# A change to a kernel

A Trainium2 kernel in Tile for eight cores. Each change is traced through the code before it is run; then its result is given, and at the end why.

## The reference

~~~python
import math
import jax, jax.numpy as jnp
from jax import lax
import numpy as np
D_MODEL = 1024
BATCH = 1
SEQ = 1024
DEPTH = 1
MIX_WIDTH = D_MODEL
ATTN_WIDTH = MIX_WIDTH // 2
POOL_WIDTH = MIX_WIDTH - ATTN_WIDTH
N_DIFF_HEADS = 4
DIFF_HEAD_DIM = ATTN_WIDTH // N_DIFF_HEADS // 2
DIFF_V_DIM = 2 * DIFF_HEAD_DIM
POOL_WINDOWS = (2, 4, 8, 16)
N_POOL_GROUPS = len(POOL_WINDOWS)
POOL_GROUP_DIM = POOL_WIDTH // N_POOL_GROUPS
IN_WIDTH = 3 * ATTN_WIDTH + POOL_WIDTH
FF_MULTIPLE = 256
D_FF = ((8 * D_MODEL + 3 * FF_MULTIPLE - 1) // (3 * FF_MULTIPLE)) * FF_MULTIPLE
Q_BLOCK = 128
NORM_EPS = 1e-5
kernel_name = "hymba_diffattn_multiscale_pool_block"
def rms_norm(x, g):
    xf = x.astype(jnp.float32)
    y = xf * lax.rsqrt(jnp.mean(xf * xf, axis=-1, keepdims=True) + NORM_EPS)
    return (y * g.astype(jnp.float32)).astype(x.dtype)
def lambda_init(layer):
    return 0.8 - 0.6 * math.exp(-0.3 * layer)
def diff_attention(q, k, v, lam):
    seq = q.shape[1]
    scale = DIFF_HEAD_DIM ** -0.5
    q1 = jnp.transpose(q[:, :, :, 0, :], (0, 2, 1, 3)) * scale
    q2 = jnp.transpose(q[:, :, :, 1, :], (0, 2, 1, 3)) * scale
    k1 = jnp.transpose(k[:, :, :, 0, :], (0, 2, 1, 3))
    k2 = jnp.transpose(k[:, :, :, 1, :], (0, 2, 1, 3))
    vh = jnp.transpose(v, (0, 2, 1, 3)).astype(jnp.float32)
    outs = []
    for blk in range(seq // Q_BLOCK):
        start = blk * Q_BLOCK
        end = start + Q_BLOCK
        mask = jnp.arange(end)[None, :] <= (start + jnp.arange(Q_BLOCK))[:, None]
        s1 = jnp.einsum('bhqd,bhkd->bhqk', q1[:, :, start:end], k1[:, :, :end]).astype(jnp.float32)
        s2 = jnp.einsum('bhqd,bhkd->bhqk', q2[:, :, start:end], k2[:, :, :end]).astype(jnp.float32)
        s1 = jnp.where(mask, s1, -jnp.inf)
        s2 = jnp.where(mask, s2, -jnp.inf)
        attn = jax.nn.softmax(s1, axis=-1) - lam * jax.nn.softmax(s2, axis=-1)
        outs.append(jnp.einsum('bhqk,bhkv->bhqv', attn, vh[:, :, :end]))
    o = jnp.concatenate(outs, axis=2)
    return jnp.transpose(o, (0, 2, 1, 3)).astype(v.dtype)
def causal_multiscale_pool(u, pool_w, pool_scale):
    seq = u.shape[1]
    pos_count = (jnp.arange(seq) + 1)[None, :, None]
    ys = []
    for g, w in enumerate(POOL_WINDOWS):
        ug = u[..., g * POOL_GROUP_DIM:(g + 1) * POOL_GROUP_DIM].astype(jnp.float32)
        cs = jnp.cumsum(ug, axis=1)
        prev = jnp.pad(cs, ((0, 0), (w, 0), (0, 0)))[:, :seq]
        count = jnp.minimum(pos_count, w).astype(jnp.float32)
        resid = (cs - prev) / count - ug
        ys.append(jnp.einsum('bsc,cd->bsd', resid, pool_w[g].astype(jnp.float32)))
    y = jnp.concatenate(ys, axis=-1) * pool_scale.astype(jnp.float32)
    return y.astype(u.dtype)
def setup_float32(seed: int = 0) -> dict:
    key = jax.random.key(0)
    ks = jax.random.split(key, 14)
    f32 = jnp.float32
    def nrm(k, shape, fan_in):
        return jax.random.normal(k, shape, f32) * (fan_in ** -0.5)
    def gain(k, shape):
        return 1.0 + 0.02 * jax.random.normal(k, shape, f32)
    return {
        "x": jax.random.normal(ks[0], (BATCH, SEQ, D_MODEL), f32),
        "norm1_g": gain(ks[1], (DEPTH, D_MODEL)),
        "w_in": nrm(ks[2], (DEPTH, D_MODEL, IN_WIDTH), D_MODEL),
        "lam_qk": 0.1 * jax.random.normal(ks[3], (DEPTH, 4, DIFF_HEAD_DIM), f32),
        "subln_g": gain(ks[4], (DEPTH, DIFF_V_DIM)),
        "pool_w": nrm(ks[5], (DEPTH, N_POOL_GROUPS, POOL_GROUP_DIM, POOL_GROUP_DIM), POOL_GROUP_DIM),
        "pool_scale": gain(ks[6], (DEPTH, POOL_WIDTH)),
        "w_out": nrm(ks[7], (DEPTH, MIX_WIDTH, D_MODEL), MIX_WIDTH),
        "norm2_g": gain(ks[8], (DEPTH, D_MODEL)),
        "w_gate": nrm(ks[9], (DEPTH, D_MODEL, D_FF), D_MODEL),
        "w_up": nrm(ks[10], (DEPTH, D_MODEL, D_FF), D_MODEL),
        "w_down": nrm(ks[11], (DEPTH, D_FF, D_MODEL), D_FF),
        "final_g": gain(ks[12], (D_MODEL,)),
    }
def reference_float32(x, norm1_g, w_in, lam_qk, subln_g, pool_w, pool_scale, w_out,
              norm2_g, w_gate, w_up, w_down, final_g):
    bsz, seq, _ = x.shape
    for layer in range(DEPTH):
        lam0 = lambda_init(layer)
        h = rms_norm(x, norm1_g[layer])
        proj = jnp.einsum('bsd,de->bse', h, w_in[layer])
        q = proj[..., :ATTN_WIDTH].reshape(bsz, seq, N_DIFF_HEADS, 2, DIFF_HEAD_DIM)
        k = proj[..., ATTN_WIDTH:2 * ATTN_WIDTH].reshape(bsz, seq, N_DIFF_HEADS, 2, DIFF_HEAD_DIM)
        v = proj[..., 2 * ATTN_WIDTH:3 * ATTN_WIDTH].reshape(bsz, seq, N_DIFF_HEADS, DIFF_V_DIM)
        u = proj[..., 3 * ATTN_WIDTH:]
        lq = lam_qk[layer].astype(jnp.float32)
        lam = (jnp.exp(jnp.sum(lq[0] * lq[1])) - jnp.exp(jnp.sum(lq[2] * lq[3])) + lam0)
        a = diff_attention(q, k, v, lam)
        a = (rms_norm(a, subln_g[layer]) * (1.0 - lam0)).reshape(bsz, seq, ATTN_WIDTH)
        p = causal_multiscale_pool(u, pool_w[layer], pool_scale[layer])
        mixed = jnp.concatenate([a, p], axis=-1)
        x = x + jnp.einsum('bse,ed->bsd', mixed, w_out[layer])
        h2 = rms_norm(x, norm2_g[layer])
        gate = jnp.einsum('bsd,df->bsf', h2, w_gate[layer])
        up = jnp.einsum('bsd,df->bsf', h2, w_up[layer])
        x = x + jnp.einsum('bsf,fd->bsd', jax.nn.silu(gate) * up, w_down[layer])
    return rms_norm(x, final_g)
_drawn_inputs = setup_float32
def setup_float32(seed=0):
    import zlib
    import numpy as np
    out = dict(_drawn_inputs(seed))
    spreads = {}
    factors = {'lam_qk': 8.0, 'subln_g': 5.884, 'pool_scale': 5.288, 'norm2_g': 5.004, 'final_g': 2.894}
    for name, (base, spread) in spreads.items():
        noise = np.random.default_rng([zlib.crc32(name.encode()), seed]).standard_normal(out[name].shape)
        drawn = base * np.exp(spread * noise) if base else spread * noise
        out[name] = __import__('jax').numpy.asarray(drawn.astype(out[name].dtype))
    for name, factor in factors.items():
        out[name] = (out[name] * factor).astype(out[name].dtype)
    return out
def setup_inputs():
    return {k: jnp.asarray(v).astype(jnp.bfloat16) for k, v in setup_float32(0).items()}
def reference(**inputs):
    out = reference_float32(**{k: v.astype(jnp.float32) for k, v in inputs.items()})
    return jax.tree.map(lambda v: v.astype(jnp.bfloat16), out)
~~~

## The kernel

This version passes the check below.

~~~python
import numpy as np
import concourse.bass as bass
from concourse import mybir
from concourse.libnrt import PhysicalAddress, get_dma_mask_from_physical, logical_to_physical_core_id
BF = mybir.dt.bfloat16
F32 = mybir.dt.float32
ACT = mybir.ActivationFunctionType
ALU = mybir.AluOpType
POOL = mybir.EngineType.Pool
GROUPS = [list(range(8))]
NT = 8
KD = 8
FT = 11
EPS = 1e-5
LAM0 = 0.8 - 0.6
ARMS = 256
def input_shard_spec():
    return {
        "w_gate": (None, None, "hbm"),
        "w_up": (None, None, "hbm"),
        "w_down": (None, "hbm", None),
    }
def _phys(arm, rank):
    return logical_to_physical_core_id(
        arm.logical - arm.logical % 8 + rank, arm.node_id_4, trn_type="TRN2")
def _route(arm, rank):
    ph = _phys(arm, rank)
    return PhysicalAddress.from_phys(ph), get_dma_mask_from_physical(arm.pa.phys, ph)
def _pair_send(tc, cc, dst, src, sem):
    for arm in tc.SwitchCoreId([POOL], n=ARMS):
        pa, mask = _route(arm, (arm.logical % 8) ^ 1)
        cc.remote_dma(dst, src, remote_sem=sem, pid=pa.pnc, routing_id=pa.rid, dma_engine_mask=mask)
    cc.wait_inc(sem, 16, acquire=[dst])
def _root_send(tc, cc, dst_of, src, sem, whole):
    for arm in tc.SwitchCoreId([POOL], n=ARMS):
        me = arm.logical % 8
        pa, mask = _route(arm, 0)
        cc.remote_dma(dst_of(me), src, remote_sem=sem, pid=pa.pnc, routing_id=pa.rid, dma_engine_mask=mask)
        if me == 0:
            total = sum(
                bin(get_dma_mask_from_physical(_phys(arm, q), arm.pa.phys)).count("1") for q in range(8))
            cc.wait_inc(sem, total, acquire=[whole])
def kernel(tc, ins, outs):
    nc = tc.nc
    out = outs[0]
    pid = nc.partition_id()
    x = ins["x"]
    w_in = ins["w_in"]
    v = nc.vector
    s = nc.scalar
    pe = nc.tensor
    with tc.sbuf_pool(name="sb", bufs=1) as sb, tc.psum_pool(name="ps", bufs=2) as ps, \
            tc.sbuf_pool(name="wk", bufs=2) as wk:
        recvA = sb.tile([128, 8, 128], BF, name="recvA")
        x2g = sb.tile([128, 2, KD, 128], BF, name="x2g")
        r2 = sb.tile([128, 2, 128], F32, name="r2")
        prec = sb.tile([128, 1024], BF, name="prec")
        xall = sb.tile([128, NT, 1024], BF, name="xall")
        fin = xall[:].rearrange("p a f -> p (a f)").rearrange("p (h a f) -> p h a f", h=2, a=8)
        ident = sb.tile([128, 128], BF, name="ident")
        mask = sb.tile([128, 128], BF, name="mask")
        ones = sb.tile([128, 128], BF, name="ones")
        nc.gpsimd.memset(ident[:], 0.0)
        nc.gpsimd.affine_select(out=ident[:], in_=ident[:], compare_op=ALU.not_equal, fill=1.0,
                                base=0, pattern=[[-1, 128]], channel_multiplier=1)
        nc.gpsimd.memset(mask[:], 0.0)
        nc.gpsimd.affine_select(out=mask[:], in_=mask[:], compare_op=ALU.is_ge, fill=-1e30,
                                base=0, pattern=[[-1, 128]], channel_multiplier=1)
        nc.gpsimd.memset(ones[:], 1.0)
        mhalf = sb.tile([128, 128], F32, name="mhalf")
        nc.gpsimd.memset(mhalf[:], -0.5)
        def rsqrt(dst, src, add_eps):
            n = src.shape[-1]
            if add_eps:
                nc.gpsimd.tensor_scalar(out=src, in0=src, scalar1=EPS, scalar2=None, op0=ALU.add)
            nc.gpsimd.tensor_tensor(out=dst, in0=src, in1=mhalf[:, 0:n], op=ALU.pow)
        icnt_np = np.zeros((8, 4, 128), np.float32)
        for c in range(8):
            for g, w in enumerate((2, 4, 8, 16)):
                icnt_np[c, g] = 1.0 / np.minimum(c * 128 + np.arange(128) + 1, w)
        icnt_dram = nc.inline_tensor(icnt_np.reshape(8, 512), name="icnt_table")
        xt = [xall[:, i, :] for i in range(NT)]
        vecs = sb.tile([21, 128], BF, name="vecs")
        wqkv = sb.tile([128, KD, 256], BF, name="wqkv")
        wu_ = sb.tile([128, KD, 512], BF, name="wu_")
        wo = sb.tile([128, 8, 1024], BF, name="wo")
        wg = sb.tile([128, KD, FT * 128], BF, name="wg")
        wup = sb.tile([128, KD, FT * 128], BF, name="wup")
        wd = sb.tile([128, FT, 1024], BF, name="wd")
        pw = sb.tile([128, 4, 128], BF, name="pw")
        lq = sb.tile([128, 4, 64], BF, name="lq")
        icnt = sb.tile([128, 4, 128], F32, name="icnt")
        gf = sb.tile([128, 1024], BF, name="gf")
        q = nc.sync
        q.dma_start(out=xt[0][:], in_=x[0, 0:128, :])
        s.dma_start(out=vecs[0:8, :], in_=ins["norm1_g"][0].rearrange("(a b) -> a b", b=128))
        s.dma_start(out=vecs[8:16, :], in_=ins["norm2_g"][0].rearrange("(a b) -> a b", b=128))
        s.dma_start(out=vecs[16:20, :], in_=ins["pool_scale"][0].rearrange("(a b) -> a b", b=128))
        s.dma_start(out=vecs[20:21, :], in_=ins["subln_g"][0].rearrange("(a b) -> a b", b=128))
        q.dma_start(out=wqkv[:, :, 0:64], in_=w_in[0, :, bass.ds(pid * 64, 64)].rearrange("(k p) c -> p k c", p=128))
        q.dma_start(out=wqkv[:, :, 64:128], in_=w_in[0, :, bass.ds(pid * 64 + 512, 64)].rearrange("(k p) c -> p k c", p=128))
        q.dma_start(out=wqkv[:, :, 128:256], in_=w_in[0, :, bass.ds((pid // 2) * 128 + 1024, 128)].rearrange("(k p) c -> p k c", p=128))
        for i in range(1, NT):
            q.dma_start(out=xt[i][:], in_=x[0, i * 128:(i + 1) * 128, :])
        q.dma_start(out=lq[:], in_=ins["lam_qk"][0].partition_broadcast(128))
        q.dma_start(out=icnt[:], in_=icnt_dram[bass.ds(pid, 1), :].rearrange("o (g t) -> (o g) t", g=4).partition_broadcast(128))
        q.dma_start(out=pw[:], in_=ins["pool_w"][0].rearrange("g c d -> c g d"))
        q.dma_start(out=wu_[:], in_=w_in[0, :, 1536:2048].rearrange("(k p) c -> p k c", p=128))
        for h in range(4):
            q.dma_start(out=wo[:, 2 * h:2 * h + 2, :], in_=ins["w_out"][0, h * 256:(h + 1) * 256, :].rearrange("(k p) c -> p k c", p=128))
        for c0, c1 in ((0, 384), (384, 768), (768, 1152), (1152, 1408)):
            for wt, src in ((wg, ins["w_gate"]), (wup, ins["w_up"])):
                q.dma_start(out=wt[:, :, c0:c1], in_=src[0, :, c0:c1].rearrange("(k p) c -> p k c", p=128))
        for a, b in ((0, 4), (4, 8), (8, 11)):
            q.dma_start(out=wd[:, a:b, :], in_=ins["w_down"][0, a * 128:b * 128, :].rearrange("(k p) c -> p k c", p=128))
        q.dma_start(out=gf[:], in_=ins["final_g"][:].partition_broadcast(128))
        with tc.collective(replica_groups=GROUPS, sems=6,
                           shared_outs=[recvA[:], x2g[:, 1], r2[:, 1], prec[:], xall[:]]) as cc:
            sA, sX, sR, sP, sF0, sF1 = cc.sems
            vt_ps = ps.tile([128, 21], BF, name="vt_ps", tag="tp")
            pe.transpose(vt_ps[:, 0:21], vecs[0:21, :], ident[0:21, 0:21])
            vt = sb.tile([128, 21], F32, name="vt")
            v.tensor_copy(out=vt[:], in_=vt_ps[:])
            sub_g = sb.tile([128, 1], F32, name="sub_g")
            v.tensor_scalar(out=sub_g[:], in0=vt[:, 20:21], scalar1=1.0 - LAM0, scalar2=None, op0=ALU.mult)
            for k in range(KD):
                v.tensor_scalar(out=wqkv[:, k, :], in0=wqkv[:, k, :], scalar1=vt[:, k:k + 1], scalar2=None, op0=ALU.mult)
            xT = sb.tile([128, KD, 16 + 1024], BF, name="xT")
            v.memset(xT[:, :, 0:16], 0.0)
            nat = sb.tile([128, NT, 384], BF, name="nat")
            nc.gpsimd.memset(nat[:, :, 0:256], 0.0)
            qkT = sb.tile([128, 2, 1024], BF, name="qkT")
            ss = sb.tile([128, NT], F32, name="ss")
            rall = sb.tile([128, 1 + NT], F32, name="rall")
            v.memset(rall[:, 0:1], 0.0)
            lsum = sb.tile([128, NT], F32, name="lsum")
            a_in = sb.tile([128, NT, 128], BF, name="a_in")
            lp = sb.tile([128, 2, 64], F32, name="lp")
            ls = sb.tile([128, 2], F32, name="ls")
            le = sb.tile([128, 2], F32, name="le")
            cs8 = sb.tile([128, 8], F32, name="cs8")
            cs = sb.tile([128, 1], F32, name="cs")
            def lam():
                lqv = lq[:].rearrange("p (a b) c -> p a b c", b=2)
                v.tensor_tensor(out=lp[:], in0=lqv[:, :, 0, :], in1=lqv[:, :, 1, :], op=ALU.mult)
                v.tensor_reduce(out=ls[:], in_=lp[:], axis=mybir.AxisListType.X, op=ALU.add)
                s.activation(out=le[:], in_=ls[:], func=ACT.Exp)
                v.memset(cs8[:], 1.0)
                t = sb.tile([128, 1], F32, name="lamt")
                v.tensor_tensor(out=t[:], in0=le[:, 1:2], in1=le[:, 0:1], op=ALU.subtract)
                v.tensor_scalar(out=cs8[:].rearrange("p (a b) -> p a b", b=2)[:, :, 1],
                                in0=cs8[:].rearrange("p (a b) -> p a b", b=2)[:, :, 1],
                                scalar1=t[:, 0:1], scalar2=LAM0, op0=ALU.mult, op1=ALU.subtract)
                v.tensor_copy(out=cs[:], in_=cs8[:, bass.ds(pid, 1)])
            def front(i):
                tok = slice(16 + i * 128, 16 + (i + 1) * 128)
                junk = wk.tile([128, 1024], BF, name="junk")
                if i in (2, 5):
                    v.scalar_tensor_tensor(out=junk[:], in0=xt[i][:], scalar=1.0 / 1024, in1=xt[i][:],
                                           op0=ALU.mult, op1=ALU.mult, accum_out=ss[:, i:i + 1])
                else:
                    s.activation(out=junk[:], in_=xt[i][:], func=ACT.Square, scale=1.0 / 32, accum_out=ss[:, i:i + 1])
                tp = ps.tile([128, KD, 128], BF, name="tp", tag="tp")
                for k in range(KD):
                    pe.transpose(tp[:, k, :], xt[i][:, k * 128:(k + 1) * 128], ident[:])
                v.tensor_copy(out=xT[:, :, tok], in_=tp[:])
                r = rall[:, 1 + i:2 + i]
                rsqrt(r, ss[:, i:i + 1], True)
                pq = ps.tile([128, 256], F32, name="pq", tag="mm")
                for k in range(KD):
                    pe.matmul(pq[:], lhsT=xT[:, k, tok], rhs=wqkv[:, k, :], start=(k == 0), stop=(k == KD - 1))
                s.activation(out=nat[:, i, 0:256].rearrange("p (a b) -> p a b", b=128)[:, :, 0:64],
                             in_=pq[:, 0:128].rearrange("p (a b) -> p a b", b=64), func=ACT.Copy, scale=r)
                s.activation(out=nat[:, i, 256:384], in_=pq[:, 128:256], func=ACT.Copy, scale=r)
                t2 = ps.tile([128, 2, 128], BF, name="t2", tag="tp")
                for a in range(2):
                    pe.transpose(t2[:, a, :], nat[:, i, a * 128:(a + 1) * 128], ident[:])
                v.tensor_copy(out=qkT[:, :, i * 128:(i + 1) * 128], in_=t2[:])
            st = {}
            def scores(i):
                n = (i + 1) * 128
                S = ps.tile([128, 1024], F32, name="S", tag="S")
                for c0 in range(0, n, 512):
                    c1 = min(n, c0 + 512)
                    diag = c1 == n
                    pe.matmul(S[:, c0:c1], lhsT=qkT[:, 0, i * 128:(i + 1) * 128], rhs=qkT[:, 1, c0:c1],
                              start=True, stop=not diag)
                    if diag:
                        pe.matmul(S[:, n - 128:n], lhsT=ident[:], rhs=mask[:], start=False, stop=True)
                nm = wk.tile([128, 1], F32, name="nm")
                v.reduce_max(out=nm[:], in_=S[:, 0:n], axis=mybir.AxisListType.X)
                v.tensor_scalar(out=nm[:], in0=nm[:], scalar1=-0.125, scalar2=None, op0=ALU.mult)
                P = wk.tile([128, 1024], BF, name="P")
                s.activation(out=P[:, 0:n], in_=S[:, 0:n], func=ACT.Exp, bias=nm[:, 0:1], scale=0.125,
                             accum_out=lsum[:, i:i + 1])
                st[i] = P
            def pv(i):
                n = i + 1
                P = st[i]
                tp = ps.tile([128, KD, 128], BF, name="tpP", tag="tp")
                for j in range(n):
                    pe.transpose(tp[:, j, :], P[:, j * 128:(j + 1) * 128], ident[:])
                PT = wk.tile([128, NT, 128], BF, name="PT")
                v.tensor_copy(out=PT[:, 0:n, :], in_=tp[:, 0:n, :])
                o = ps.tile([128, 128], F32, name="o", tag="mm")
                for j in range(n):
                    pe.matmul(o[:], lhsT=PT[:, j, :], rhs=nat[:, j, 256:384], start=(j == 0), stop=(j == n - 1))
                rl = wk.tile([128, 1], F32, name="rl")
                v.reciprocal(out=rl[:], in_=lsum[:, i:i + 1])
                v.tensor_scalar(out=a_in[:, i, :], in0=o[:], scalar1=rl[:, 0:1], scalar2=cs[:, 0:1],
                                op0=ALU.mult, op1=ALU.mult)
            front(0)
            front(1)
            scores(0)
            lam()
            for i in range(2, NT):
                front(i)
                scores(i - 1)
                pv(i - 2)
            scores(7)
            pv(6)
            pv(7)
            inc = cc.remote_dma_broadcast_einops(recvA[:], a_in[:], remote_sem=sA, rearrange="R p S f -> S p R f")
            cc.wait_inc(sA, inc, acquire=[recvA[:]])
            mixT = sb.tile([128, 8, 128], BF, name="mixT")
            xo = sb.tile([128, KD, 144], BF, name="xo")
            v.tensor_copy(out=xo[:], in_=xT[:, :, bass.ds(pid * 128, 144)])
            ro = sb.tile([128, 2], F32, name="ro")
            v.tensor_copy(out=ro[:], in_=rall[:, bass.ds(pid, 2)])
            dg = sb.tile([128, 2, 128], BF, name="dg")
            for a in range(2):
                v.tensor_scalar(out=dg[:, a, :], in0=ident[:], scalar1=ro[:, a:a + 1], scalar2=None, op0=ALU.mult)
            rb_ps = ps.tile([128, 256], F32, name="rb_ps", tag="mm")
            pe.matmul(rb_ps[:], lhsT=ones[:], rhs=dg[:].rearrange("p a b -> p (a b)"), start=True, stop=True)
            rb = sb.tile([128, 144], F32, name="rb")
            s.copy(out=rb[:], in_=rb_ps[:, 112:256])
            for k in range(KD):
                s.activation(out=wu_[:, k, :], in_=wu_[:, k, :], func=ACT.Copy, scale=vt[:, k:k + 1])
            us = sb.tile([128, 4, 144], F32, name="us")
            for hh in range(2):
                up = ps.tile([128, 2, 144], F32, name="up", tag="mm")
                for g in range(2):
                    gg = hh * 2 + g
                    for k in range(KD):
                        pe.matmul(up[:, g, :], lhsT=wu_[:, k, gg * 128:(gg + 1) * 128], rhs=xo[:, k, :],
                                  start=(k == 0), stop=(k == KD - 1))
                for g in range(2):
                    v.tensor_tensor(out=us[:, hh * 2 + g, :], in0=up[:, g, :], in1=rb[:], op=ALU.mult)
            A = [sb.tile([128, 4 - l, 144], F32, name=f"A{l}") for l in range(4)]
            v.tensor_tensor(out=A[0][:, :, 1:144], in0=us[:, :, 1:144], in1=us[:, :, 0:143], op=ALU.add)
            v.tensor_tensor(out=A[1][:, :, 3:144], in0=A[0][:, 1:, 3:144], in1=A[0][:, 1:, 1:142], op=ALU.add)
            v.tensor_tensor(out=A[2][:, :, 7:144], in0=A[1][:, 1:, 7:144], in1=A[1][:, 1:, 3:140], op=ALU.add)
            v.tensor_tensor(out=A[3][:, :, 15:144], in0=A[2][:, 1:, 15:144], in1=A[2][:, 1:, 7:136], op=ALU.add)
            res = sb.tile([128, 4, 128], F32, name="res")
            for g in range(4):
                v.tensor_tensor(out=res[:, g, :], in0=A[g][:, 0, 16:144], in1=icnt[:, g, :], op=ALU.mult)
            resb = sb.tile([128, 4, 128], BF, name="resb")
            v.tensor_tensor(out=resb[:], in0=res[:], in1=us[:, :, 16:144], op=ALU.subtract)
            pp = ps.tile([128, 4, 128], F32, name="pp", tag="mm")
            for g in range(4):
                pe.matmul(pp[:, g, :], lhsT=pw[:, g, :], rhs=resb[:, g, :], start=True, stop=True)
            for g in range(4):
                s.activation(out=mixT[:, 4 + g, :], in_=pp[:, g, :], func=ACT.Copy, scale=vt[:, 16 + g:17 + g])
            ah = sb.tile([128, 4, 128], F32, name="ah")
            rv = recvA[:].rearrange("p (h s) f -> p h s f", s=2)
            v.tensor_tensor(out=ah[:], in0=rv[:, :, 0, :], in1=rv[:, :, 1, :], op=ALU.add)
            ssh = sb.tile([128, 4], F32, name="ssh")
            an = sb.tile([128, 4, 128], BF, name="an")
            for h in range(4):
                junk = wk.tile([128, 128], BF, name="junkh")
                s.activation(out=junk[:], in_=ah[:, h, :], func=ACT.Square, scale=128.0 ** -0.5, accum_out=ssh[:, h:h + 1])
            rsqrt(ssh[:], ssh[:], True)
            for h in range(4):
                v.tensor_scalar(out=an[:, h, :], in0=ah[:, h, :], scalar1=ssh[:, h:h + 1], scalar2=None, op0=ALU.mult)
            at = ps.tile([128, 4, 128], BF, name="at", tag="tp")
            for h in range(4):
                pe.transpose(at[:, h, :], an[:, h, :], ident[:])
            v.tensor_scalar(out=mixT[:, 0:4, :], in0=at[:], scalar1=sub_g[:, 0:1], scalar2=None, op0=ALU.mult)
            x1T = sb.tile([128, KD, 128], BF, name="x1T")
            sq = sb.tile([128, KD, 128], BF, name="sq")
            xps = ps.tile([128, KD, 128], F32, name="xps", tag="S")
            for dt in range(KD):
                for n_, e in enumerate((4, 5, 6, 7, 0, 1, 2, 3)):
                    pe.matmul(xps[:, dt, :], lhsT=wo[:, e, dt * 128:(dt + 1) * 128], rhs=mixT[:, e, :],
                              start=(n_ == 0), stop=(n_ == 7))
                v.tensor_tensor(out=x1T[:, dt, :], in0=xps[:, dt, :], in1=xo[:, dt, 16:144], op=ALU.add)
                v.tensor_scalar(out=x2g[:, 0, dt, :], in0=x1T[:, dt, :], scalar1=vt[:, 8 + dt:9 + dt], scalar2=None, op0=ALU.mult)
                s.activation(out=sq[:, dt, :], in_=x1T[:, dt, :], func=ACT.Square)
            _pair_send(tc, cc, x2g[:, 1], x2g[:, 0], sX)
            s2 = ps.tile([128, 128], F32, name="s2", tag="mm")
            for dt in range(KD):
                pe.matmul(s2[:], lhsT=ones[:], rhs=sq[:, dt, :], start=(dt == 0), stop=(dt == KD - 1))
            m2 = sb.tile([128, 128], F32, name="m2")
            v.tensor_scalar(out=m2[:], in0=s2[:], scalar1=1.0 / 1024, scalar2=EPS, op0=ALU.mult, op1=ALU.add)
            rsqrt(r2[:, 0], m2[:], False)
            _pair_send(tc, cc, r2[:, 1], r2[:, 0], sR)
            actT = sb.tile([128, FT, 2, 128], BF, name="actT")
            for f in range(FT):
                gu = ps.tile([128, 2, 2, 128], F32, name="gu", tag="mm")
                for a, wt in enumerate((wg, wup)):
                    for k in range(KD):
                        pe.matmul(gu[:, a], lhsT=wt[:, k, f * 128:(f + 1) * 128], rhs=x2g[:, :, k, :],
                                  start=(k == 0), stop=(k == KD - 1))
                gs = wk.tile([128, 2, 2, 128], BF, name="gs")
                for a in range(2):
                    v.tensor_tensor(out=gs[:, a], in0=gu[:, a], in1=r2[:], op=ALU.mult)
                sg = wk.tile([128, 2, 128], BF, name="sg")
                s.activation(out=sg[:], in_=gs[:, 0], func=ACT.Silu)
                v.tensor_tensor(out=actT[:, f], in0=sg[:], in1=gs[:, 1], op=ALU.mult)
            dP = ps.tile([128, 1024], F32, name="dP", tag="S")
            psend = sb.tile([128, 1024], BF, name="psend")
            for c in range(2):
                cs_ = slice(c * 512, (c + 1) * 512)
                for f in range(FT):
                    pe.matmul(dP[:, cs_], lhsT=actT[:, f, 1], rhs=wd[:, f, cs_], start=(f == 0), stop=(f == FT - 1))
                v.tensor_copy(out=psend[:, cs_], in_=dP[:, cs_])
            _pair_send(tc, cc, prec[:], psend[:], sP)
            dO = ps.tile([128, 1024], F32, name="dO", tag="S")
            ssf = sb.tile([128, 2], F32, name="ssf")
            rf = sb.tile([128, 1], F32, name="rf")
            for c in range(2):
                cs_ = slice(c * 512, (c + 1) * 512)
                for f in range(FT):
                    pe.matmul(dO[:, cs_], lhsT=actT[:, f, 0], rhs=wd[:, f, cs_], start=(f == 0), stop=False)
                for j in range(4):
                    dt = c * 4 + j
                    pe.matmul(dO[:, dt * 128:(dt + 1) * 128], lhsT=x1T[:, dt, :], rhs=ident[:], start=False, stop=False)
                pe.matmul(dO[:, cs_], lhsT=ident[:], rhs=prec[:, cs_], start=False, stop=True)
                junk = wk.tile([128, 512], BF, name="junkf")
                s.activation(out=junk[:], in_=dO[:, cs_], func=ACT.Square, scale=1.0 / 32, accum_out=ssf[:, c:c + 1])
            v.tensor_tensor(out=rf[:], in0=ssf[:, 0:1], in1=ssf[:, 1:2], op=ALU.add)
            rsqrt(rf[:], rf[:], True)
            fo = sb.tile([128, 2, 512], BF, name="fo")
            for c, sem in ((0, sF0), (1, sF1)):
                cs_ = slice(c * 512, (c + 1) * 512)
                v.scalar_tensor_tensor(out=fo[:, c, :], in0=dO[:, cs_], scalar=rf[:, 0:1], in1=gf[:, cs_],
                                       op0=ALU.mult, op1=ALU.mult)
                _root_send(tc, cc, lambda me, c=c: fin[:, c, me, :], fo[:, c, :], sem, fin[:, c])
                nc.sync.dma_start(out=out[0].rearrange("(a p) f -> p a f", p=128)[:, :, cs_], in_=fin[:, c])
~~~

## The check

Each version is built for the chip and then run in the instruction-level simulator with its race detector on. The run must end, and the outputs must be finite and agree with the reference within bounds. A version can fail by a data race, a semaphore race, a deadlock, NaN or inf, wrong values, a read of memory that it has not written, or a refusal by the build. The simulator fills memory that was never written with NaN and refuses most reads of bytes that still belong to an earlier tile. Tile gives a tile its slot at its first write; tiles of one tag take their slots in the order in which the code first writes them, while other ready work may be reordered; a deadlock over slots is found when the kernel is built.

## Change 1, to the kernel above

~~~diff
--- before.py
+++ after.py
@@ -56,7 +56,19 @@
         r2 = sb.tile([128, 2, 128], F32, name="r2")
         prec = sb.tile([128, 1024], BF, name="prec")
         xall = sb.tile([128, NT, 1024], BF, name="xall")
-        fin = xall[:].rearrange("p a f -> p (a f)").rearrange("p (h a f) -> p h a f", h=2, a=8)
+        fin = sb.tile([128, 2, 8, 512], BF, name="fin")
+        xflat = xall[:].rearrange("p a f -> p (a f)")
+        used = [0]
+        def late(*shape):
+            n = int(np.prod(shape))
+            ap = xflat[:, used[0]:used[0] + n]
+            used[0] += n
+            assert used[0] <= NT * 1024
+            if len(shape) == 2:
+                return ap.rearrange("p (a b) -> p a b", a=shape[0])
+            if len(shape) == 3:
+                return ap.rearrange("p (a b c) -> p a b c", a=shape[0], b=shape[1])
+            return ap
         ident = sb.tile([128, 128], BF, name="ident")
         mask = sb.tile([128, 128], BF, name="mask")
         ones = sb.tile([128, 128], BF, name="ones")
@@ -90,7 +102,8 @@
         pw = sb.tile([128, 4, 128], BF, name="pw")
         lq = sb.tile([128, 4, 64], BF, name="lq")
         icnt = sb.tile([128, 4, 128], F32, name="icnt")
-        gf = sb.tile([128, 1024], BF, name="gf")
+        gf = late(1024)
+        v.memset(fin[:], 0.0)
         q = nc.sync
         q.dma_start(out=xt[0][:], in_=x[0, 0:128, :])
         s.dma_start(out=vecs[0:8, :], in_=ins["norm1_g"][0].rearrange("(a b) -> a b", b=128))
@@ -113,9 +126,8 @@
                 q.dma_start(out=wt[:, :, c0:c1], in_=src[0, :, c0:c1].rearrange("(k p) c -> p k c", p=128))
         for a, b in ((0, 4), (4, 8), (8, 11)):
             q.dma_start(out=wd[:, a:b, :], in_=ins["w_down"][0, a * 128:b * 128, :].rearrange("(k p) c -> p k c", p=128))
-        q.dma_start(out=gf[:], in_=ins["final_g"][:].partition_broadcast(128))
         with tc.collective(replica_groups=GROUPS, sems=6,
-                           shared_outs=[recvA[:], x2g[:, 1], r2[:, 1], prec[:], xall[:]]) as cc:
+                           shared_outs=[recvA[:], x2g[:, 1], r2[:, 1], prec[:], fin[:]]) as cc:
             sA, sX, sR, sP, sF0, sF1 = cc.sems
             vt_ps = ps.tile([128, 21], BF, name="vt_ps", tag="tp")
             pe.transpose(vt_ps[:, 0:21], vecs[0:21, :], ident[0:21, 0:21])
@@ -152,8 +164,8 @@
                                 in0=cs8[:].rearrange("p (a b) -> p a b", b=2)[:, :, 1],
                                 scalar1=t[:, 0:1], scalar2=LAM0, op0=ALU.mult, op1=ALU.subtract)
                 v.tensor_copy(out=cs[:], in_=cs8[:, bass.ds(pid, 1)])
-            def front(i):
-                tok = slice(16 + i * 128, 16 + (i + 1) * 128)
+            tps, pqs, Ps, PTs = {}, {}, {}, {}
+            def f_tr(i):
                 junk = wk.tile([128, 1024], BF, name="junk")
                 if i in (2, 5):
                     v.scalar_tensor_tensor(out=junk[:], in0=xt[i][:], scalar=1.0 / 1024, in1=xt[i][:],
@@ -163,20 +175,22 @@
                 tp = ps.tile([128, KD, 128], BF, name="tp", tag="tp")
                 for k in range(KD):
                     pe.transpose(tp[:, k, :], xt[i][:, k * 128:(k + 1) * 128], ident[:])
-                v.tensor_copy(out=xT[:, :, tok], in_=tp[:])
+                v.tensor_copy(out=xT[:, :, 16 + i * 128:16 + (i + 1) * 128], in_=tp[:])
+                rsqrt(rall[:, 1 + i:2 + i], ss[:, i:i + 1], True)
+            def f_proj(i):
+                tok = slice(16 + i * 128, 16 + (i + 1) * 128)
                 r = rall[:, 1 + i:2 + i]
-                rsqrt(r, ss[:, i:i + 1], True)
                 pq = ps.tile([128, 256], F32, name="pq", tag="mm")
                 for k in range(KD):
                     pe.matmul(pq[:], lhsT=xT[:, k, tok], rhs=wqkv[:, k, :], start=(k == 0), stop=(k == KD - 1))
                 s.activation(out=nat[:, i, 0:256].rearrange("p (a b) -> p a b", b=128)[:, :, 0:64],
                              in_=pq[:, 0:128].rearrange("p (a b) -> p a b", b=64), func=ACT.Copy, scale=r)
                 s.activation(out=nat[:, i, 256:384], in_=pq[:, 128:256], func=ACT.Copy, scale=r)
+            def f_qk(i):
                 t2 = ps.tile([128, 2, 128], BF, name="t2", tag="tp")
                 for a in range(2):
                     pe.transpose(t2[:, a, :], nat[:, i, a * 128:(a + 1) * 128], ident[:])
                 v.tensor_copy(out=qkT[:, :, i * 128:(i + 1) * 128], in_=t2[:])
-            st = {}
             def scores(i):
                 n = (i + 1) * 128
                 S = ps.tile([128, 1024], F32, name="S", tag="S")
@@ -193,35 +207,43 @@
                 P = wk.tile([128, 1024], BF, name="P")
                 s.activation(out=P[:, 0:n], in_=S[:, 0:n], func=ACT.Exp, bias=nm[:, 0:1], scale=0.125,
                              accum_out=lsum[:, i:i + 1])
-                st[i] = P
-            def pv(i):
+                Ps[i] = P
+            def pv_t(i):
                 n = i + 1
-                P = st[i]
                 tp = ps.tile([128, KD, 128], BF, name="tpP", tag="tp")
                 for j in range(n):
-                    pe.transpose(tp[:, j, :], P[:, j * 128:(j + 1) * 128], ident[:])
+                    pe.transpose(tp[:, j, :], Ps[i][:, j * 128:(j + 1) * 128], ident[:])
                 PT = wk.tile([128, NT, 128], BF, name="PT")
                 v.tensor_copy(out=PT[:, 0:n, :], in_=tp[:, 0:n, :])
+                PTs[i] = PT
+            def pv_m(i):
+                n = i + 1
                 o = ps.tile([128, 128], F32, name="o", tag="mm")
                 for j in range(n):
-                    pe.matmul(o[:], lhsT=PT[:, j, :], rhs=nat[:, j, 256:384], start=(j == 0), stop=(j == n - 1))
+                    pe.matmul(o[:], lhsT=PTs[i][:, j, :], rhs=nat[:, j, 256:384], start=(j == 0), stop=(j == n - 1))
                 rl = wk.tile([128, 1], F32, name="rl")
                 v.reciprocal(out=rl[:], in_=lsum[:, i:i + 1])
                 v.tensor_scalar(out=a_in[:, i, :], in0=o[:], scalar1=rl[:, 0:1], scalar2=cs[:, 0:1],
                                 op0=ALU.mult, op1=ALU.mult)
-            front(0)
-            front(1)
-            scores(0)
-            lam()
-            for i in range(2, NT):
-                front(i)
-                scores(i - 1)
-                pv(i - 2)
-            scores(7)
-            pv(6)
-            pv(7)
+            f_tr(0)
+            for t in range(NT + 5):
+                if t + 1 < NT:
+                    f_tr(t + 1)
+                if 0 <= t - 2 < NT:
+                    scores(t - 2)
+                if t < NT:
+                    f_proj(t)
+                if 0 <= t - 4 < NT:
+                    pv_m(t - 4)
+                if 0 <= t - 1 < NT:
+                    f_qk(t - 1)
+                if 0 <= t - 3 < NT:
+                    pv_t(t - 3)
+                if t == 2:
+                    lam()
             inc = cc.remote_dma_broadcast_einops(recvA[:], a_in[:], remote_sem=sA, rearrange="R p S f -> S p R f")
             cc.wait_inc(sA, inc, acquire=[recvA[:]])
+            q.dma_start(out=gf, in_=ins["final_g"][:].partition_broadcast(128))
             mixT = sb.tile([128, 8, 128], BF, name="mixT")
             xo = sb.tile([128, KD, 144], BF, name="xo")
             v.tensor_copy(out=xo[:], in_=xT[:, :, bass.ds(pid * 128, 144)])
@@ -234,15 +256,16 @@
             pe.matmul(rb_ps[:], lhsT=ones[:], rhs=dg[:].rearrange("p a b -> p (a b)"), start=True, stop=True)
             rb = sb.tile([128, 144], F32, name="rb")
             s.copy(out=rb[:], in_=rb_ps[:, 112:256])
+            xg = sb.tile([128, KD, 144], BF, name="xg")
             for k in range(KD):
-                s.activation(out=wu_[:, k, :], in_=wu_[:, k, :], func=ACT.Copy, scale=vt[:, k:k + 1])
+                v.tensor_scalar(out=xg[:, k, :], in0=xo[:, k, :], scalar1=vt[:, k:k + 1], scalar2=None, op0=ALU.mult)
             us = sb.tile([128, 4, 144], F32, name="us")
             for hh in range(2):
                 up = ps.tile([128, 2, 144], F32, name="up", tag="mm")
                 for g in range(2):
                     gg = hh * 2 + g
                     for k in range(KD):
-                        pe.matmul(up[:, g, :], lhsT=wu_[:, k, gg * 128:(gg + 1) * 128], rhs=xo[:, k, :],
+                        pe.matmul(up[:, g, :], lhsT=wu_[:, k, gg * 128:(gg + 1) * 128], rhs=xg[:, k, :],
                                   start=(k == 0), stop=(k == KD - 1))
                 for g in range(2):
                     v.tensor_tensor(out=us[:, hh * 2 + g, :], in0=up[:, g, :], in1=rb[:], op=ALU.mult)
@@ -254,7 +277,7 @@
             res = sb.tile([128, 4, 128], F32, name="res")
             for g in range(4):
                 v.tensor_tensor(out=res[:, g, :], in0=A[g][:, 0, 16:144], in1=icnt[:, g, :], op=ALU.mult)
-            resb = sb.tile([128, 4, 128], BF, name="resb")
+            resb = late(4, 128)
             v.tensor_tensor(out=resb[:], in0=res[:], in1=us[:, :, 16:144], op=ALU.subtract)
             pp = ps.tile([128, 4, 128], F32, name="pp", tag="mm")
             for g in range(4):
@@ -265,7 +288,7 @@
             rv = recvA[:].rearrange("p (h s) f -> p h s f", s=2)
             v.tensor_tensor(out=ah[:], in0=rv[:, :, 0, :], in1=rv[:, :, 1, :], op=ALU.add)
             ssh = sb.tile([128, 4], F32, name="ssh")
-            an = sb.tile([128, 4, 128], BF, name="an")
+            an = late(4, 128)
             for h in range(4):
                 junk = wk.tile([128, 128], BF, name="junkh")
                 s.activation(out=junk[:], in_=ah[:, h, :], func=ACT.Square, scale=128.0 ** -0.5, accum_out=ssh[:, h:h + 1])
@@ -276,8 +299,8 @@
             for h in range(4):
                 pe.transpose(at[:, h, :], an[:, h, :], ident[:])
             v.tensor_scalar(out=mixT[:, 0:4, :], in0=at[:], scalar1=sub_g[:, 0:1], scalar2=None, op0=ALU.mult)
-            x1T = sb.tile([128, KD, 128], BF, name="x1T")
-            sq = sb.tile([128, KD, 128], BF, name="sq")
+            x1T = late(KD, 128)
+            sq = late(KD, 128)
             xps = ps.tile([128, KD, 128], F32, name="xps", tag="S")
             for dt in range(KD):
                 for n_, e in enumerate((4, 5, 6, 7, 0, 1, 2, 3)):
@@ -294,7 +317,7 @@
             v.tensor_scalar(out=m2[:], in0=s2[:], scalar1=1.0 / 1024, scalar2=EPS, op0=ALU.mult, op1=ALU.add)
             rsqrt(r2[:, 0], m2[:], False)
             _pair_send(tc, cc, r2[:, 1], r2[:, 0], sR)
-            actT = sb.tile([128, FT, 2, 128], BF, name="actT")
+            actT = late(FT, 2, 128)
             for f in range(FT):
                 gu = ps.tile([128, 2, 2, 128], F32, name="gu", tag="mm")
                 for a, wt in enumerate((wg, wup)):
@@ -308,13 +331,13 @@
                 s.activation(out=sg[:], in_=gs[:, 0], func=ACT.Silu)
                 v.tensor_tensor(out=actT[:, f], in0=sg[:], in1=gs[:, 1], op=ALU.mult)
             dP = ps.tile([128, 1024], F32, name="dP", tag="S")
-            psend = sb.tile([128, 1024], BF, name="psend")
+            psend = sq.rearrange("p a b -> p (a b)")
             for c in range(2):
                 cs_ = slice(c * 512, (c + 1) * 512)
                 for f in range(FT):
                     pe.matmul(dP[:, cs_], lhsT=actT[:, f, 1], rhs=wd[:, f, cs_], start=(f == 0), stop=(f == FT - 1))
                 v.tensor_copy(out=psend[:, cs_], in_=dP[:, cs_])
-            _pair_send(tc, cc, prec[:], psend[:], sP)
+            _pair_send(tc, cc, prec[:], psend, sP)
             dO = ps.tile([128, 1024], F32, name="dO", tag="S")
             ssf = sb.tile([128, 2], F32, name="ssf")
             rf = sb.tile([128, 1], F32, name="rf")
@@ -330,7 +353,7 @@
                 s.activation(out=junk[:], in_=dO[:, cs_], func=ACT.Square, scale=1.0 / 32, accum_out=ssf[:, c:c + 1])
             v.tensor_tensor(out=rf[:], in0=ssf[:, 0:1], in1=ssf[:, 1:2], op=ALU.add)
             rsqrt(rf[:], rf[:], True)
-            fo = sb.tile([128, 2, 512], BF, name="fo")
+            fo = late(2, 512)
             for c, sem in ((0, sF0), (1, sF1)):
                 cs_ = slice(c * 512, (c + 1) * 512)
                 v.scalar_tensor_tensor(out=fo[:, c, :], in0=dO[:, cs_], scalar=rf[:, 0:1], in1=gf[:, cs_],
~~~

### Trace

**Step 1. The hunks, in order.**
- `fin` becomes its own tile of 2·8·512·2 = 16384 B; `xflat` and `late` hand out successive ranges of `xall`.
- `gf` becomes `late(1024)`; `v.memset(fin[:], 0.0)` is added.
- The early `gf` load goes; `fin[:]` replaces `xall[:]` in `shared_outs`.
- `front` splits into `f_tr`, `f_proj`, `f_qk`, and `pv` into `pv_t`, `pv_m`. Tags tp, mm, S, P and PT are touched.
- A skewed loop over `t` replaces the driver; the `gf` load follows the `sA` wait.
- `xg` is new, 8·144·2 = 2304 B; `wu_` is no longer scaled.
- `resb`, `an`, `x1T`, `sq`, `actT` and `fo` become `late` ranges; `psend` is a view of `sq`.

**Step 2. Ranges of `late`.** In elements: gf 0–1024, resb 1024–1536, an 1536–2048, x1T 2048–3072, sq 3072–4096, actT 11·2·128 = 2816 giving 4096–6912, fo 6912–7936. The assertion limit is 8192, so it holds. The ranges are disjoint apart from psend on sq. Shapes of length 2 and 3 get their rearrangement, and `actT[:, f, 1]` is a [128,128] slice with unit step. Every range starts at an even byte, which the Trainium skill's SBUF page asks of bf16.

**Step 3. SBUF space.** Removed are gf 2048, resb 1024, an 1024, x1T 2048, sq 2048, actT 5632, psend 2048 and fo 2048, which is 17920 B. Added are fin 16384 and xg 2304, which is 18688 B. The growth is 768 B. The total needs adding, because the weights are large.
- Tiles ahead of the collective: recvA 2048, x2g 4096, r2 1024, prec 2048, xall 16384, fin 16384, ident/mask/ones 768, mhalf 512, vecs 256, wqkv 4096, wu_ 8192, wo 16384, wg/wup/wd 67584, pw 1024, lq 512, icnt 2048: 143360.
- vt 96, sub_g 32, xT 16640, nat 6144, qkT 4096, ss/rall/lsum 128, a_in 2048, lp 512, ls/le/cs8/cs/lamt 160: 29856, running 173216.
- mixT 2048, xo 2304, xg 2304, ro 32, dg 512, rb 576, us 2304, A 5760, res 2048, ah 2048, ssh 32, m2 512, ssf/rf 64: 20544, running 193760.
- wk, twice: junk 2048, nm 32, P 2048, PT 2048, rl 32, junkh 256, gs 1024, sg 512, junkf 1024 = 9024, so 18048. The total is 211808.

The Trainium skill's SBUF page leaves about 208 KiB, 212992 B, after the descriptor scratch. About 1184 B remain. The sum fits, with little margin for any allocation not printed.

**Step 4. PSUM.** tp is 2048 B, mm 2048 B, S 4096 B, two slots each: 2+2+4 = 8 banks, as before.

**Step 5. The skewed loop, data order.** Before the loop `f_tr(0)` runs.
- t=0: f_tr(1), f_proj(0). The latter reads xT of tile 0 and rall[:,1], both written by f_tr(0).
- t=1: f_tr(2), f_proj(1), f_qk(0), reading nat[0] from t=0.
- t=2: f_tr(3), scores(0), f_proj(2), f_qk(1), lam. scores(0) reads qkT tile 0, written at t=1.
- t=3: scores(1) reads qkT 0–1 (f_qk(1) ran at t=2), then f_qk(2), pv_t(0) on P(0).
- t=4: scores(2), pv_m(0): PT(0) from t=3, lsum[:,0] from t=2, cs from lam at t=2.
- t=7: no f_tr(8); scores(5), f_proj(7), pv_m(3), f_qk(6), pv_t(4).
- t=9: scores(7) reads qkT 0–7, f_qk(7) having run at t=8. pv_t(7) is at t=10, pv_m(7) at t=11, and t=12 is empty.

All eight a_in tiles are written before the broadcast. `lam` has a local `t`, so the loop counter is untouched.

**Step 6. Can slots close a cycle?** P(i+2) is first written at t=i+4; P(i) is last read by pv_t(i) at t=i+3. PT(i+2) is written at t=i+5; PT(i) is last read by pv_m(i) at t=i+4. Hence two slots suffice. In tp, each of tp, t2 and tpP is evacuated by a `v.tensor_copy` inside the same function. pq is drained by two ACT copies, and o by the a_in write. S is consumed by reduce_max and Exp within `scores`. Each release comes earlier in code than the write that needs the slot, so the code order itself is a valid order. While both are live, pq and o sit in different mm slots, hence different banks; in this loop no two open accumulation groups share a zero region.

**Step 7. Are the reused xall bytes still being read?** The readers of `xall` are the PE transposes and Square or `scalar_tensor_tensor` in f_tr, ending with f_tr(7) at t=6. Their new writers are local instructions on the same tile, so the write-after-read is tracked. The `gf` DMA covers xt[0], whose readers end with f_tr(0), and it is traced later. fo crosses xt[6] and xt[7], which are long consumed.

No remote write now lands in xall, because `fin` has its own bytes. Thus a faster peer cannot overwrite this core's x1T, actT or fo.

**Step 8. psend over sq.** sq is read by the eight `s2` matmuls; psend is written after dP, whose actT depends on r2, which depends on s2. The order is real data flow on top of overlap tracking. psend is then only read by `_pair_send`.

**Step 9. Who writes fin before it is read?** On cores 1–7 nothing arrives, yet `nc.sync.dma_start(... in_=fin[:, c])` reads it. `v.memset(fin[:], 0.0)` covers all 8192 elements, so the read is of written bytes. On core 0 all eight senders write `fin[:, c, me, :]`, and `cc.wait_inc(sem, total, acquire=[whole])` precedes the output DMA. c=0 and c=1 use disjoint halves and separate semaphores.

**Step 10. Can a peer's write to core 0 meet its memset?** The memset is ahead of the collective, and `fin[:]` is listed in `shared_outs`. The ready protocol is not printed. A second path exists anyway: a peer's root send follows its wait on `sA`, which needs core 0's a_in broadcast. Those a_in writes are VectorE instructions after the memset, and the page gives that queue as strict FIFO.

**Step 11. gf and xg.** gf is loaded inside the collective on `nc.sync` and first read at the final `scalar_tensor_tensor`; overlap tracking on the same range of `xall` carries the dependency. Folding norm1_g into xg rather than wu_ gives the same products, with rounding on the other operand. xg covers all 144 columns, and `rb` still scales. The per-partition F32 scalar and SBUF operands are legal on VectorE.

**Step 12. Weighing.** No fault was found. The riskiest new access is the remote write and final read of `fin`, closed by the memset, `shared_outs` and the acquire. The residual risk is the SBUF margin of about 1,200 B, which would show as a build refusal. The forecast is that it will pass.

Verdict before the run: it passes the check (chance of passing: 83 in 100).

### Result

The version passed the check.

## Why change 1 passed

A near version gave wrong values:

~~~text
AssertionError: relative error 9.999800e-01 > 2e-2
assert 0.9999799829723425 < 0.02
~~~

From that version to this one:

~~~diff
--- before.py
+++ after.py
@@ -127,5 +127,4 @@
         for a, b in ((0, 4), (4, 8), (8, 11)):
             q.dma_start(out=wd[:, a:b, :], in_=ins["w_down"][0, a * 128:b * 128, :].rearrange("(k p) c -> p k c", p=128))
-        q.dma_start(out=gf, in_=ins["final_g"][:].partition_broadcast(128))
         with tc.collective(replica_groups=GROUPS, sems=6,
                            shared_outs=[recvA[:], x2g[:, 1], r2[:, 1], prec[:], fin[:]]) as cc:
@@ -245,4 +244,5 @@
             inc = cc.remote_dma_broadcast_einops(recvA[:], a_in[:], remote_sem=sA, rearrange="R p S f -> S p R f")
             cc.wait_inc(sA, inc, acquire=[recvA[:]])
+            q.dma_start(out=gf, in_=ins["final_g"][:].partition_broadcast(128))
             mixT = sb.tile([128, 8, 128], BF, name="mixT")
             xo = sb.tile([128, KD, 144], BF, name="xo")
~~~

`gf = late(1024)` is the first `late` range, elements 0 to 1023 of `xall`, which are exactly `xt[0]`. The easiest place to break this is the position of the load of `final_g`.

The code decides the case. A tracked tile holds whatever the latest write in code order left there, and the framework keeps that order but cannot tell which value was meant. `f_tr(0)` reads `xt[0]` in its Square activation and in `pe.transpose(tp[:, k, :], xt[i][:, k * 128:(k + 1) * 128], ident[:])`. In this version `q.dma_start(out=gf, ...)` stands after those readers, behind the driver loop and `cc.wait_inc(sA, ...)`. It is therefore a write after a read that waits, and its own reader is the final `scalar_tensor_tensor`.

The near version had the same load ahead of the collective, after the load of `xt[0]` and before `f_tr(0)`. Token tile 0 was thus `final_g` repeated on 128 partitions. It fed the projection, the keys and values seen by later tiles, and, through `xT` and `xo`, the residual. All of it is ordered and finite, so no race arises and the run ends with "relative error 9.999800e-01 > 2e-2". In the first kernel the early load was harmless because `gf` was a tile of its own.

The trace in hindsight. The forecast was right. Step 7 decided it: the `gf` DMA covers `xt[0]`, "whose readers end with f_tr(0)", and the load comes later in the code. Step 3 recounts to 211808 B, leaving about 1,200 B of about 208 KiB, and Step 5's loop trips agree with the code. Step 12 ranked `fin` as riskiest, while the near version broke at `gf`. Step 10 noted the ready protocol as not printed, then rested on the data path through `sA` and on the order of the VectorE queue instead. That last link is not secured by the printed code, because a strict FIFO keeps the issued order while ready work may be reordered before issue. The pass settles that the build finds space, that the skewed loop closes no slot cycle, and that the simulator finds no race on `fin`; a chip run is not run.

To carry over. When a buffer becomes a view of a tile used earlier, check that every write through the view, a preload above all, stands in the code after the last read of the old contents. Dependency tracking preserves the written order even when that order destroys the data.
